# A change to a kernel

A Trainium2 kernel in raw Bass. Each change is traced through the code before it is run; then its result is given, and at the end why.

## The inputs

From the reference program:

~~~python
D_MODEL = 1024
BATCH = 1
SEQ = 512
DEPTH = 1
GRID_W = 64
CTX_LEN = 256
D_MIX = D_MODEL
GLA_WIDTH = D_MIX // 2
GLA_HEADS = 4
GLA_DV = GLA_WIDTH // GLA_HEADS
GLA_DK = GLA_DV // 2
GLA_QK = GLA_HEADS * GLA_DK
GLA_LOWRANK = 16
GLA_TAU = 16.0
GLA_CHUNK = 64
SC_WIDTH = D_MIX - GLA_WIDTH
D_FF = 2816
EPS = 1e-6
COL_K = 0
COL_V = COL_K + GLA_QK
COL_AF = COL_V + GLA_WIDTH
COL_AB = COL_AF + GLA_LOWRANK
COL_Q = COL_AB + GLA_LOWRANK
COL_OG = COL_Q + GLA_QK
COL_SB = COL_OG + GLA_WIDTH
COL_SC = COL_SB + SC_WIDTH
COL_SX = COL_SC + SC_WIDTH
D_IN = COL_SX + SC_WIDTH
POOL_WINDOWS = (2, 4, 8, 16)
N_POOL_GROUPS = len(POOL_WINDOWS)
POOL_WIDTH = D_MODEL
POOL_GROUP = POOL_WIDTH // N_POOL_GROUPS
HEAD_DIM = 64
N_Q_HEADS = D_MODEL // HEAD_DIM
N_KV_HEADS = 2
GQA_GROUP = N_Q_HEADS // N_KV_HEADS
WINDOW = 128
BLOCK = 128
ROPE_DIM = HEAD_DIM // 4
ROPE_THETA = 500000.0
Q_WIDTH = N_Q_HEADS * HEAD_DIM
KV_WIDTH = N_KV_HEADS * HEAD_DIM
CONV_WIDTH = 3
def setup_inputs(seed=0):
    out = dict(first_inputs(seed))
    for name, value in second_inputs(seed + 1).items():
        if name != "x":
            out[name + "_2"] = value
    return out
def setup_inputs(seed=0):
    import zlib
    import numpy as np
    out = dict(_drawn_inputs(seed))
    spreads = {}
    factors = {'b_af': 3.888,
     'b_ab': 5.084,
     'g_head': 3.786,
     'b_sc': 8.0,
     'b_cf': 8.0,
     'attn_norm_2': 2.886,
     'b_gate_2': 3.86,
     'q_norm_2': 8.0,
     'k_norm_2': 8.0,
     'sinks_2': 52.571,
     'conv_b_2': 5.133,
     'ffn_norm_2': 3.351}
    for name, (base, spread) in spreads.items():
        noise = np.random.default_rng([zlib.crc32(name.encode()), seed]).standard_normal(out[name].shape)
        drawn = base * np.exp(spread * noise) if base else spread * noise
        out[name] = jnp.asarray(drawn.astype(out[name].dtype))
    for name, factor in factors.items():
        out[name] = (out[name] * factor).astype(out[name].dtype)
    return out
~~~

## The kernel

This version passes the check below. Parts that the changes do not touch are left out, as marked.

~~~python
import concourse.bass as bass
from concourse import mybir
from contextlib import ExitStack
import numpy as np
F32 = mybir.dt.float32
F32R = mybir.dt.float32r
I32 = mybir.dt.int32
ALU = mybir.AluOpType
ACT = mybir.ActivationFunctionType
AX = mybir.AxisListType
P = 128
D = 1024
T = 512
TC = 256
KT = D // P
EPS = 1e-6
GH, DK, DV = 4, 64, 128
TAU = 16.0
CHUNKS = T // P
# ... lines 20 to 22 left out
GRID = 64
ROWS = T // GRID
QH, HD = 16, 64
KV = 2
NQK = QH + KV
HALF_ROPE = 8
BLOCKS = T // P
POOL_WINDOWS = (2, 4, 8, 16)
COL_K, COL_V, COL_AF, COL_Q, COL_OG = 0, 256, 768, 800, 1056
# ... lines 32 to 34 left out
PAR_ROWS = [("b_ada", 48), ("g_pre_mix", 8), ("g_post_mix", 8), ("g_pre_ffn", 8), ("g_post_ffn", 8),
# ... lines 36 to 40 left out
for _name, _n in PAR_ROWS:
    if _name:
        PAR[_name] = _at
    _at += _n
PAR_TILES = -(-_at // P)
# ... lines 46 to 52 stand in the diff
LEVELS = [64, 32, 16, 8, 4, 2, 1]
def shape_constants():
    c = np.zeros((P, CONST_COLS), np.float32)
    put = lambda name, a: c.__setitem__((slice(None), slice(CONST[name], CONST[name] + a.shape[-1])), a)
    i = np.arange(P)
# ... lines 58 to 64 left out
    band = (k[None, :] <= i[:, None] + P) & (i[:, None] + P - k[None, :] < P)
    put("band", np.where(band, 0.0, -1e30))
    s = np.where(i < DK, 1.0 / TAU, -1.0 / TAU)[:, None]
    put("sign", s)
    put("nsign", -s)
    put("eps", np.full((P, 1), EPS))
# ... lines 71 to 76 stand in the diff
    put("inv_count", np.broadcast_to(n, (P, n.size)))
    return c
def shape_masks():
    i = np.arange(P)
# ... lines 81 to 85 left out
    for _ in range(3):
# ... lines 87 to 90 left out
class Order:
    def __init__(self, engine, semaphore):
        self.engine, self.semaphore, self.count, self.loop = engine, semaphore, 0, None
    def done(self, instruction):
        instruction.then_inc(self.semaphore, 1)
        self.count += 1
# ... lines 97 to 103 left out
def build_program(nc, a, out):
    ctx = ExitStack()
    scope = [ctx]
    def sb(name, shape, dt=F32):
        return scope[-1].enter_context(nc.sbuf_tensor(name, shape, dt))
    held = [0]
    def region(kb, *groups):
        made = {}
        for group in groups:
            with ExitStack() as g:
                used = 0
                for name, shape, dt in group:
                    made[name] = g.enter_context(nc.sbuf_tensor(name, shape, dt))
                    used += int(np.prod(shape[1:])) * (1 if dt == mybir.dt.uint8 else 4)
                assert used <= kb * 1024, (group[0][0], used / 1024)
        held[0] += 1
        sb(f"region_{held[0]}", [P, kb * 256])
        return made
    xT = sb("xT", [P, KT, T])
    cst = sb("cst", [P, CONST_COLS])
    masks = sb("masks", [P, len(LEVELS), P], I32)
    par = sb("par", [P, PAR_TILES * P])
# ... lines 126 to 132 stand in the diff
    dec = sb("dec", [P, GH, ALL_CHUNKS])
    small = sb("small", [P, 96])
    head_eps = sb("head_eps", [P, BLOCKS])
    token_root, token_rinv = sb("token_root", [P, 7, 4]), sb("token_rinv", [P, 7, 4])
    head_root, head_rinv = sb("head_root", [P, CHUNKS, GH]), sb("head_rinv", [P, CHUNKS, GH])
    head_norms = sb("head_norms", [P, 2, HD])
    sinks = sb("sinks", [P, QH])
    positions = sb("positions", [P, BLOCKS], I32)
# ... lines 141 to 143 left out
    H = region(32, [("h_hi", [P, KT, T], F32R), ("h_lo", [P, KT, T], F32R)], [("result", [P, BLOCKS, D], F32)],
               [("mo2", [P, KT, T], F32)])
    h_hi, h_lo, result, mo2 = H["h_hi"], H["h_lo"], H["result"], H["mo2"]
    N = region(14, [("norm_sq", [P, 2, T], F32), ("norm_acc", [P, T], F32), ("norm_root", [P, T], F32),
# ... lines 148 to 152 left out
    M = {}
    with ExitStack() as mix1:
# ... lines 155 to 157 left out
        M |= region(44, [("ada_first", [P, 5, KT, 2 * P], F32)],
                    [("p1", [P, GH, T], F32), ("p2", [P, GH, T], F32), ("G", [P, ALL_CHUNKS, 512], F32),
                     ("SS", [P, CHUNKS, 512], F32), ("ada", [P, 2, 2, 512], F32)],
                    [("yg_hi", [P, 4, T], F32R), ("yg_lo", [P, 4, T], F32R), ("og", [P, GH, T], F32)])
        M |= region(2, [("ada_acc_0", [P, 512], F32)])
        M |= region(24, [("x_tok", [P, ALL_CHUNKS, D], F32)],
# ... lines 164 to 170 stand in the diff
        scope.append(ffn1)
        M |= region(88, [("f_hi", [P, FT, T], F32R), ("f_lo", [P, FT, T], F32R)])
        M |= region(8, [("f_acc", [P, 2, T], F32), ("f_act", [P, 2, T], F32)])
# ... lines 174 to 185 left out
    norm_sq, norm_acc, norm_root, norm_rinv, norm_t, g_e, g_z, g_att, g_qe, ada_acc_1, kd, v2, pt_sb, o_tok = N.values()
    hc_hi, hc_lo, ys_hi, ys_lo, p1, p2, yg_hi, yg_lo = (M[k] for k in (
        "hc_hi", "hc_lo", "ys_hi", "ys_lo", "p1", "p2", "yg_hi", "yg_lo"))
    x_tok, v_tok, B, mo, G, og, SS, ctxT, k_ctx, s_tmp, oT, ada = (M[k] for k in (
# ... lines 190 to 196 stand in the diff
    ps = ctx.enter_context(nc.psum_tensor("ps", [P, 8, 512], F32))
    def const(name, n=1, rows=P):
        return cst[0:rows, CONST[name]:CONST[name] + n]
    def column(name, i=0, n=1):
        return par[:, bass.ds(PAR[name] + i, n)]
# ... lines 202 to 210 stand in the diff
    sems = {}
    def S(name):
        if name not in sems:
            sems[name] = ctx.enter_context(nc.semaphore(name))
        return sems[name]
    def columns(w, first):
        return lambda i: (w[0:D, bass.ds(first + P * i, P)].rearrange("(k p) m -> p k m", p=P), KT)
# ... lines 218 to 228 left out
    w_in, w_in2 = a["w_in"], a["w_in_2"]
# ... lines 230 to 247 left out
    FIRST, at = {}, 0
    for name, n, _, _ in PHASES:
# ... lines 250 to 252 left out
    ADA_PAIRS, FIRST_SLOTS = 8, 5
    ADA_PIECES = 32
    raw_loaded = [S(f"raw_loaded_{s}") for s in range(4)]
    ada_first_loaded = [S(f"ada_first_loaded_{s}") for s in range(FIRST_SLOTS)]
# ... lines 257 to 262 left out
        return range(0, PIECE_SLOTS) if u == 3 else range(min(4 * u - 11, ADA_PIECES), min(4 * u - 7, ADA_PIECES)) if u > 3 else ()
    def load_par_rows(engine, half):
        engine.wait_ge(S("rows_cleared"), 1)
# ... lines 266 to 271 stand in the diff
    TILED = [3]
    ADDS = {0: 7, 1: 7, 2: 6, 4: 6, 5: 7, 6: 7}
    def added(k, n):
# ... lines 275 to 281 left out
    HEAD_PARTS = [slice(0, QH // 2), slice(QH // 2, QH), slice(QH, NQK)]
# ... lines 283 to 306 left out
    def _(sp):
        def load_unit(u, slot, source):
            src, n = source
            if not isinstance(u, int) or u >= 4:
                sp.wait_ge(S("lo_split"), u - 3)
            used = n * src.shape[-1]
            sp.dma_start(raw[:, slot, 0:used].rearrange("p (k m) -> p k m", k=n), src).then_inc(raw_loaded[slot], 16)
        def load_ada(n):
            if n >= PIECE_SLOTS:
                sp.wait_ge(S("ada_added"), 2 * (n - PIECE_SLOTS) + 2)
# ... lines 317 to 332 stand in the diff
                if period == 1:
                    return source(turn * 4 + r)
# ... lines 335 to 345 stand in the diff
                    for r in range(12):
                        load_unit(turn * 12 + (u0 + r), (u0 + r) % 4, source(turn * 4 + r // 3, r % 3))
                continue
# ... lines 349 to 354 left out
        for n, (k0, k1, t0, t1) in enumerate(OUT_GROUPS):
            sp.wait_ge(S("result_copied"), n + 1)
            cols = slice(k0 * P, k1 * P)
            sp.dma_start(out[t0 * P:(t1 + 1) * P, cols].rearrange("(t p) d -> p t d", p=P), result[:, t0:t1 + 1, cols])\
                .then_inc(S("stored"), 16)
        sp.wait_ge(S("stored"), 16 * len(OUT_GROUPS))
    @block.gpsimd
    def _(pool):
        HEAD_COLUMNS = 16
        def split(u, slot, loads):
# ... lines 365 to 368 left out
            pool.tensor_tensor(w_hi[:, slot % 2, 0:HEAD_COLUMNS], few, const("ones", HEAD_COLUMNS), ALU.mult).then_inc(S("hi_split"), 1)
            pool.tensor_scalar(w_hi[:, slot % 2, HEAD_COLUMNS:], raw[:, slot, HEAD_COLUMNS:], 1.0, 0.0, ALU.mult, ALU.add)\
                .then_inc(S("hi_split"), 1)
# ... lines 372 to 378 stand in the diff
                for u in range(first, first + 4):
                    split(turn * 4 + u, u % 4, turn * 16 + 16 * (u // 4 + 1))
            for u in range(first + 4 * turns, end):
                split(u, u % 4, 16 * (u // 4 + 1))
        def residual_odd():
            for m in range(1, KT, 2):
                pool.wait_ge(S("branch_normed"), m + 1)
                pool.tensor_tensor(xT[:, m, :], xT[:, m, :], norm_t[:, 1, :], ALU.add).then_inc(S("x_ready_pool"), 1)
# ... lines 387 to 398 left out
    def _(pe):
# ... lines 400 to 405 left out
        def channels(dst, slot, hi, lo, tiles=range(KT), first=0, last=KT - 1):
            for k in tiles:
                mm = triple(dst, w_hi[:, slot, k * P:(k + 1) * P], w_lo[:, slot, k * P:(k + 1) * P],
                            hi[:, k, :], lo[:, k, :], k == first, k == last)
            return mm
        def tokens(dst, slot, hi, lo, k, k_unit, width, t, first, last):
# ... lines 412 to 420 stand in the diff
                        continue
                    if n == 0:
                        pe.wait_ge(*h_done(i, k))
                    elif k == 0:
                        wait_unit(u + 1)
# ... lines 426 to 436 stand in the diff
            if chunk == 0:
                pe.wait_ge(S("proj_copied"), 8)
            for i in range(4):
                mm = nc.tensor.matmul(ps[:, 1, 4 * chunk + i:4 * chunk + i + 1], ada_acc[chunk % 2][:, i * P:(i + 1) * P],
                                      const("ones"), start=True, stop=True)
            mm.then_inc(S("ada_out"), 1)
# ... lines 443 to 450 stand in the diff
                for t in range(n // P):
                    mm = nc.tensor.matmul(ps[:, stat_bank(k), t:t + 1], norm_sq[:, (KT - 1) % 2, t * P:(t + 1) * P], const("mean"),
                                          start=False, stop=True, skip_group_check=True)
            mm.then_inc(S("norm_ss"), 1)
        def spread(k, n, done):
            pe.wait_ge(S("norm_inverted"), SUMMED.index(k) + 1)
            for t in range(n // P):
                mm = nc.tensor.matmul(ps[:, stat_bank(k), t * P:(t + 1) * P], token_rinv[:, k, t:t + 1].broadcast_to([P, P]),
                                      const("ident", P), start=True, stop=True)
            mm.then_inc(S(done), 1)
        def sum_tiles(k, bank_free):
            pe.wait_ge(*bank_free)
            for m in range(KT):
# ... lines 464 to 509 stand in the diff
                pe.wait_ge(S("gw_loaded"), 64)
            if c >= 2:
                pe.wait_ge(S("gate_min"), c - 1)
            nc.tensor.matmul(ps[:, 4 + c % 2, :], al[:, c * P:(c + 1) * P], gw[:, :], start=True, stop=True)\
# ... lines 514 to 525 left out
        def of_ctx(u, bank):
            for k in range(KT):
                if u == 0:
# ... lines 529 to 536 stand in the diff
        for c in range(3):
            gates(c)
        wait_unit(2)
        channels(ps[:, 0, :], 0, h_hi, h_lo)
# ... lines 541 to 543 left out
        pe.wait_ge(S("mod_ready"), 1)
        pe.wait_ge(S("norm_scaled"), 2 * KT)
        for u in (3, 4):
            wait_unit(u)
            channels(ps[:, 3 + u, :], u % 2, h_hi, h_lo).then_inc(S("units_done"), 1)
# ... lines 549 to 565 left out
        def branch(tile, part):
            n, half = part // 2, part % 2
            u = FIRST["branch"] + 4 * tile + n
            if half == 0:
# ... lines 570 to 574 left out
                elif n == 1:
                    pe.wait_ge(S("mod_ready"), 2)
# ... lines 577 to 607 left out
        def level(c, n):
# ... lines 609 to 611 left out
            pe.wait_ge(S("z_ready"), 2 * step + 2)
            if step >= 1:
# ... lines 614 to 621 stand in the diff
            mm.then_inc(S("level_mm"), 1)
        def diagonal(c):
# ... lines 624 to 629 left out
        def outputs(c):
            pe.wait_ge(S("att_taken"), taken(LV * c + LV - 1))
            pe.wait_ge(S("qe_ready"), 2 * (c + 1))
            pe.wait_ge(S("states_done"), CHUNKS)
            for h in range(GH):
                cols = slice(h * P, (h + 1) * P)
# ... lines 636 to 649 left out
        def out_tile(name, m, hi, lo, ready):
# ... lines 651 to 654 left out
            for k in range(4):
                if m == 0:
                    pe.wait_ge(S("y_ready"), ready + k + 1)
                at = k * 256 + (m % 2) * P
# ... lines 659 to 664 left out
        for c in range(CHUNKS):
            for n in range(LV):
# ... lines 667 to 669 left out
                elif n >= 2:
                    if n == 2:
                        pe.wait_ge(S("branch_act"), 2 * CHUNKS)
                        pe.wait_ge(S("branch_dve"), 3 * CHUNKS)
# ... lines 674 to 687 left out
        pe.wait_ge(S("head_scaled"), CHUNKS)
# ... lines 689 to 694 left out
        sum_tiles(3, (S("rinv_ready"), 3))
        def ffn(i, up, down, modulation, between):
# ... lines 697 to 701 left out
            for r in (2, 3):
# ... lines 703 to 708 left out
                channels(ps[:, r, :], (f + r) % 2, h_hi, h_lo).then_inc(S("units_done"), 1)
# ... lines 710 to 737 left out
        def token_units(name, n_k, width, bank, first_wait, after=lambda i: None):
# ... lines 739 to 771 left out
        def turn_heads(n):
# ... lines 773 to 776 left out
            for r in range(4):
                src = qkv[:, n // 2, (4 * (n % 2) + r) * P:(4 * (n % 2) + r + 1) * P] if n < 8 else \
                    kd[:, r, (n - 8) * P:(n - 7) * P]
                mm = nc.tensor.transpose(ps[:, 2 + n % 2, r * P:(r + 1) * P], src, const("ident", P))
# ... lines 781 to 803 left out
        for i in range(2):
            u = FIRST["wpool"] + i
            wait_unit(u)
            for n in range(4):
# ... lines 808 to 811 left out
                for kk in range(2):
                    at = ((g % 2) * 2 + kk) * 256 + m * P
# ... lines 814 to 818 left out
        def scores(s):
# ... lines 820 to 825 left out
            for i in range(4):
                h = 4 * g + i
                rows = slice((h % 2) * HD, (h % 2) * HD + HD)
                dst = ps[:, 2 + i % 2, (i // 2) * 256 + (0 if n else P):(i // 2) * 256 + 256]
# ... lines 830 to 832 left out
        def turn_probs(s):
# ... lines 834 to 841 left out
            for i in range(4):
                for half in halves(n):
                    at = (i % 2) * 256 + half * P
# ... lines 845 to 848 left out
        def weigh(s):
# ... lines 850 to 853 left out
            for i in range(4):
                h = 4 * g + i
                for half in halves(n):
                    at = (i % 2) * 256 + half * P
# ... lines 858 to 904 left out
                mm = nc.tensor.transpose(ps[:, OUT_BANKS[n], r * P:(r + 1) * P], xT[:, k, t * P:(t + 1) * P], const("ident", P))
# ... lines 906 to 915 left out
    @block.scalar
    def _(act):
# ... lines 918 to 928 stand in the diff
                elif k - 1 in SUMMED:
                    act.wait_ge(S("norm_added"), added(k - 1, ADDS[k - 1]))
# ... lines 931 to 939 stand in the diff
        def load_sqrt(i):
            activate(small[:, 82 + i:83 + i], const("one"), ACT.Sqrt).then_inc(S("sqrt_loaded"), 1)
        def root(k, n=T):
            act.wait_ge(S("norm_ss"), k + 1)
            if k in TILED:
                activate(norm_root[:, :], ps[:, 7, :], ACT.Sqrt, bias=const("eps")).then_inc(S("norm_rooted"), 1)
                return
            activate(token_root[:, k, 0:n // P], ps[:, stat_bank(k), 0:n // P], ACT.Sqrt, bias=const("eps")).then_inc(S("norm_rooted"), 1)
        def shifted(i, m, dst, shift, n=T):
            act.wait_ge(S("norm_scaled"), KT * i + m + 1)
            activate(dst[:, m, :], normed(m)[:, 0:n], ACT.Identity, bias=shift(m)).then_inc(S("h_hi_ready"), 1)
# ... lines 951 to 985 stand in the diff
        def copy_k(j):
            act.wait_ge(S("units_done"), FIRST["k"] + j + 1)
            bank = 2 - 2 * j
            for i in range(2):
                activate(p2[0:DK, 2 * j + i, :], ps[i * DK:(i + 1) * DK, bank, :], ACT.Copy).then_inc(S("proj_copied"), 1)
                activate(k_ctx[0:DK, 2 * j + i, :], ps[i * DK:(i + 1) * DK, bank + 1, 0:TC], ACT.Copy).then_inc(S("proj_copied"), 1)
# ... lines 992 to 995 left out
        activate(al[0:32, 0:T], ps[0:32, 0, :], ACT.Copy).then_inc(S("low_copied"), 1)
        activate(al[0:32, T:T + TC], ps[0:32, 1, 0:TC], ACT.Copy).then_inc(S("low_copied"), 1)
# ... lines 998 to 1004 left out
        for f, kw in ((ACT.Exp, {"scale": -1.0}), (ACT.Ln, {"bias": const("one")})):
# ... lines 1006 to 1011 left out
            order.wait()
# ... lines 1013 to 1026 left out
        for c in range(ALL_CHUNKS):
            activate(v_tok[:, c, :], ps[:, 2 + c, :], ACT.Copy).then_inc(S("v_copied"), 1)
        for n in range(ALL_CHUNKS):
# ... lines 1030 to 1038 left out
            activate((g_qe, g_att)[n % 2][:, :], ps[:, 4 + 3 * (n % 2), :], ACT.Copy).then_inc(S("ket_copied"), 1)
        def exp_level(step):
# ... lines 1041 to 1044 left out
            activate(e[:, :, 1, :], e[:, :, 1, :], ACT.Exp, scale=const("sign")).then_inc(S("e_ready"), 1)
            activate(e[:, :, 0, :], e[:, :, 0, :], ACT.Exp, scale=const("nsign")).then_inc(S("e_ready"), 1)
# ... lines 1047 to 1053 left out
        def branch_in(i):
# ... lines 1055 to 1062 left out
            activate(c_sc[:, :], ps[:, 2, :], ACT.Copy).then_inc(S("branch_act"), 1)
# ... lines 1064 to 1069 left out
        def branch_hi(i):
            act.wait_ge(S("branch_dve"), 3 * i + 3)
            activate(ys_hi[:, i, :], c_acc[:, :], ACT.Copy).then_inc(S("y_hi_ready"), 1)
# ... lines 1073 to 1165 left out
        def head_squares(i):
            cols = HEAD_PARTS[i]
            cols = slice(cols.start * HD, cols.stop * HD)
# ... lines 1169 to 1177 left out
        for n, (name, cols) in enumerate((("q2a", slice(0, 512)), ("q2b", slice(512, 1024)))):
# ... lines 1179 to 1200 left out
        def turned(n):
            act.wait_ge(S("q_turned"), n + 1)
            if n < 8:
                activate(qT[:, 4 * (n % 2):4 * (n % 2) + 4, (n // 2) * P:(n // 2 + 1) * P],
                         ps[:, 2 + n % 2, :].rearrange("p (k t) -> p k t", k=4), ACT.Copy).then_inc(S("qT_copied"), 1)
            else:
                activate(kT[:, n - 8, :], ps[:, 2 + n % 2, :], ACT.Copy).then_inc(S("qT_copied"), 1)
# ... lines 1208 to 1243 left out
        def copy_probs(s):
# ... lines 1245 to 1247 left out
            for i in range(2):
                act.wait_ge(S("probs_turned"), 2 * s + i + 1)
                v = lambda t: t.rearrange("p (h c t) -> p h c t", h=2, c=2)[:, :, (0 if n else 1):, :]
                activate(v(pt_sb[:, i, :]), v(ps[:, 4 + i, :]), ACT.Copy).then_inc(S("pt_copied"), 1)
# ... lines 1252 to 1266 left out
        for k in range(KT):
# ... lines 1268 to 1271 left out
            activate(y2_hi[:, k, :], qT[:, k, :], ACT.Copy).then_inc(S("y2_hi_ready"), 1)
        load_sqrt(1)
        for m in range(KT):
            act.wait_ge(*x_done(2, m))
            activate(h_hi[:, m, :], xT[:, m, :], ACT.Copy, scale=column("ffn_norm_2", m)).then_inc(S("h_hi_ready"), 1)
            square(6, m, lambda m: xT[:, m, :], lambda m: act.wait_ge(*x_done(2, m)))
# ... lines 1278 to 1280 left out
        for n, (k0, k1, t0, t1) in enumerate(OUT_GROUPS):
            act.wait_ge(S("result_turned"), n + 1)
            used = (k1 - k0) * (t1 + 1 - t0) * P
            activate(result[:, t0:t1 + 1, k0 * P:k1 * P], ps[:, OUT_BANKS[n], 0:used].rearrange("p (t d) -> p t d", t=t1 + 1 - t0),
                     ACT.Copy).then_inc(S("result_copied"), 1)
    @block.vector
# ... lines 1287 to 1307 stand in the diff
        def add_square(k, m, n):
# ... lines 1309 to 1316 stand in the diff
                vec.reciprocal(norm_rinv[:, :], norm_root[:, :]).then_inc(S("rinv_ready"), 1)
                return
            vec.reciprocal(token_rinv[:, k, 0:n // P], token_root[:, k, 0:n // P]).then_inc(S("norm_inverted"), 1)
        def scaled(i, m, src, scale, n, rinv):
            if m >= 4:
                dve.wait_ge(*h_done(i, m - 4))
            elif i == 1:
                dve.wait_ge(*h_done(0, m + 4))
            vec.scalar_tensor_tensor(normed(m)[:, 0:n], src(m), scale(m), rinv, ALU.mult, ALU.mult)\
                .then_inc(S("norm_scaled"), 1)
        def low_part(i, m, hi, lo, shift, n=T):
            if i >= 2 and m % 2:
                return
            dve.wait_ge(S("h_hi_ready"), KT * i + m + 1)
            vec.scalar_tensor_tensor(lo[:, m, :], normed(m)[:, 0:n], shift(m), hi[:, m, :].bitcast(F32),
                                     ALU.add, ALU.subtract).then_inc(S("h_ready"), 1)
        def modulated(k, i, src, scale, shift, hi, lo, n=T):
            dve.wait_ge(S("rinv_ready"), k + 1)
            rinv = norm_rinv[:, :] if k in TILED else ps[:, stat_bank(k), 0:n]
            for m in range(KT):
                scaled(i, m, src, scale, n, rinv)
                if m >= 1:
# ... lines 1339 to 1350 stand in the diff
            if i == 0:
# ... lines 1352 to 1358 stand in the diff
            dve.wait_ge(ada_loaded[n % PIECE_SLOTS], 16 * (n // PIECE_SLOTS + 1))
            chunk = n // 4
            acc = ada_acc[chunk % 2][:, :]
# ... lines 1362 to 1372 left out
        def late_modulation():
            dve.wait_ge(S("ada_out"), 8)
            order.done(vec.tensor_tensor(mod[:, 16:48, 0], ps[:, 1, 0:32], column("b_ada", 16, 32), ALU.add))
            order.wait()
            order.done(vec.tensor_tensor(gate_out[:, 0, :], mod[:, 16:24, 0], column("g_post_mix", 0, KT), ALU.mult))
            order.done(vec.tensor_tensor(gate_out[:, 1, :], mod[:, 40:48, 0], column("g_post_ffn", 0, KT), ALU.mult))
            vec.scalar_tensor_tensor(scale_in[:, 2, :], mod[:, 32:40, 0], 1.0, column("g_pre_ffn", 0, KT), ALU.add, ALU.mult)\
                .then_inc(S("mod_ready"), 1)
# ... lines 1381 to 1385 left out
        vec.tensor_copy(p1[DK:P, :, :], p2[0:DK, :, :]).then_inc(S("p_copied"), 1)
        vec.tensor_copy(k_ctx[DK:P, :, :], k_ctx[0:DK, :, :]).then_inc(S("p_copied"), 1)
# ... lines 1388 to 1395 left out
        vec.tensor_copy(p2[DK:P, :, :], p1[0:DK, :, :]).then_inc(S("p_copied"), 1)
# ... lines 1397 to 1402 left out
        order.wait()
        dve.wait_ge(S("p_copied"), 3)
        def ke_offset(n, c):
            if n >= 2:
                dve.wait_ge(S("ke_ready"), n - 1)
            vec.tensor_tensor(g_e[:, n % 2, :].rearrange("p (h t) -> p h t", h=GH), Bc[:, :, c, :],
                              dec[:, :, c:c + 1].broadcast_to([P, GH, P]), ALU.subtract).then_inc(S("ke_offset"), 1)
# ... lines 1410 to 1458 left out
        def take(step):
# ... lines 1460 to 1466 left out
            for bank, side in ((4, 1), (5, 0)):
                dst = flat(g_att[:, :], n)[:, :, :, side, :]
                src = ps[:, bank, 0:256].rearrange("p (h b t) -> p h b t", h=GH, t=half)
# ... lines 1470 to 1491 left out
        def branch_taps(i):
            dve.wait_ge(S("conv_center"), i + 1)
            acc, p = (t[:, :].rearrange("p (r c) -> p r c", c=GRID) for t in (c_acc, c_p))
# ... lines 1495 to 1520 left out
        def advance(rows, dst, src, c):
            for h in range(GH):
                cols = slice(h * P, (h + 1) * P)
# ... lines 1524 to 1566 left out
        def gated_residual(k, r, gate, mo_tile, hs):
# ... lines 1568 to 1571 left out
            for m in range(KT + 1):
                if m < KT:
                    if m >= 2:
                        dve.wait_ge(*x_done(r, m - 2))
                    src = mo_tile if m == 0 else ps[:, m - 1, :]
# ... lines 1577 to 1588 left out
        def ffn_pair(i, up, j, s, n):
            acc = f_acc[:, s, :]
# ... lines 1591 to 1595 left out
            if i == 0:
# ... lines 1597 to 1599 left out
                for dr, dc in taps:
                    cut = lambda d, n: (slice(max(0, 1 - d), n - max(0, d - 1)), slice(max(0, d - 1), n - max(0, 1 - d)))
# ... lines 1602 to 1656 left out
        turned = 2 * HALF_ROPE
# ... lines 1658 to 1754 left out
        def maxima(s):
# ... lines 1756 to 1761 left out
            for i in range(4):
                h = 4 * g + i
                at = (i // 2) * 256
# ... lines 1765 to 1864 left out
~~~

## The check

Each version is built for the chip and then run in the instruction-level simulator with its race detector on. The run must end, and the outputs must be finite and agree with the reference within bounds. A version can fail by a data race, a semaphore race, a deadlock, NaN or inf, wrong values, a read of memory that it has not written, or a refusal by the build. The simulator fills memory that was never written with NaN and refuses most reads of bytes that still belong to an earlier tile. The race detector takes semaphore waits and drains, with what follows from them, as order. Queue order serves between TensorE's matmuls and transposes, except in the row-tile case below; on another engine it does not order a compute instruction's write after an earlier compute instruction's read, whatever the distance. It also counts as data races, when nothing orders them, two engines on one PSUM bank and 32-partition quadrant, reads included; two matmuls from different row tiles of one tiling mode into one bank and quadrant; and two Pool instructions in which different Q7 cores both read or both write the same 16 partitions, the cores being counted from each operand's start partition. A wait on an engine's compute instruction covers its earlier compute instructions. Most reads of SBUF or PSUM bytes last written under another tensor's name are refused, padding included.

## Change 1, to the kernel above

~~~diff
--- before.py
+++ after.py
@@ -46,7 +46,7 @@
 CONST = {}
 CONST_COLS = 0
 for _name, _n in [("ident", P), ("upto", P), ("from", P), ("ones", 16), ("mean", 1), ("head_mean", 1),
-                  ("band", 2 * P), ("sign", 1), ("nsign", 1), ("eps", 1), ("eps4", 1), ("one", 1), ("zero", 1), ("half_pi", 1), ("inv_freq", HALF_ROPE),
+                  ("band", 2 * P), ("sign", 1), ("nsign", 1), ("eps", 1), ("eps4", 1), ("one", 1), ("zero", 1), ("half_pi", 1), ("pick", 2), ("inv_freq", HALF_ROPE),
                   ("inv_count", 16 * len(POOL_WINDOWS))]:
     CONST[_name] = CONST_COLS
     CONST_COLS += _n
@@ -71,6 +71,7 @@
     put("eps4", np.full((P, 1), 4 * EPS))
     put("one", np.ones((P, 1)))
     put("half_pi", np.full((P, 1), np.pi / 2))
+    put("pick", (i[:, None] % 32 == np.arange(2)[None, :]) * 1.0)
     f = np.float32(500000.0) ** (-np.arange(0, 2 * HALF_ROPE, 2, dtype=np.float32) / np.float32(2 * HALF_ROPE))
     put("inv_freq", np.broadcast_to(f, (P, HALF_ROPE)))
     n = np.stack([1.0 / np.minimum(np.arange(16) + 1.0, w) for w in POOL_WINDOWS]).reshape(1, -1)
@@ -126,7 +127,7 @@
     raw = sb("raw", [P, 4, 1024])
     w_hi = sb("w_hi", [P, 2, 1024], F32R)
     w_lo = sb("w_lo", [P, 2, 1024], F32R)
-    cond = sb("cond", [P, KT, 2])
+    cond = sb("cond", [P, KT, 32])
     mod = sb("mod", [P, 48, 2])
     scale_in = sb("scale_in", [P, 3, KT])
     gate_out = sb("gate_out", [P, 2, KT])
@@ -164,7 +165,7 @@
                     [("v_tok", [P, ALL_CHUNKS, 512], F32), ("B", [P, GH, T + TC], F32)],
                     [("mo", [P, KT, T], F32)])
         M |= region(8, [("ctxT", [P, KT, TC], F32)], [("k_ctx", [P, GH, TC], F32), ("s_tmp", [P, 512], F32)], [("oT", [P, GH, T], F32)])
-        M |= region(6, [("par_rows", [P, PAR_TILES, P], F32)], [("al", [33, T + TC], F32), ("gw", [33, 512], F32)],
+        M |= region(6, [("par_rows", [P, PAR_TILES, P], F32), ("cond_rows", [P, P], F32)], [("al", [33, T + TC], F32), ("gw", [33, 512], F32)],
                     [("c_sc", [P, T], F32), ("c_p", [P, T], F32), ("c_acc", [P, T], F32)])
         scope.pop()
     with ExitStack() as ffn1:
@@ -190,7 +191,7 @@
         "x_tok", "v_tok", "B", "mo", "G", "og", "SS", "ctxT", "k_ctx", "s_tmp", "oT", "ada"))
     ada_first = M["ada_first"]
     ada_acc = (M["ada_acc_0"], ada_acc_1)
-    par_rows, al, gw, c_sc, c_p, c_acc = (M[k] for k in ("par_rows", "al", "gw", "c_sc", "c_p", "c_acc"))
+    par_rows, cond_rows, al, gw, c_sc, c_p, c_acc = (M[k] for k in ("par_rows", "cond_rows", "al", "gw", "c_sc", "c_p", "c_acc"))
     f_hi, f_lo, f_acc, f_act = (M[k] for k in ("f_hi", "f_lo", "f_acc", "f_act"))
     pl_hi, pl_lo, y2_hi, y2_lo, ya, qkv, rinv_2, ga, squares2, qT, kT, pw, rot, scores_sb = (M[k] for k in (
         "pl_hi", "pl_lo", "y2_hi", "y2_lo", "ya", "qkv", "rinv_2", "ga", "squares2", "qT", "kT", "pw", "rot", "scores_sb"))
@@ -202,9 +203,12 @@
     LV = len(LEVELS)
     def taken(step):
         return 2 * step + 2 + (step + 1) // LV
+    TURN_BANKS = [0, 1, 6, 7]
+    PAIR_ORDER = [4, 5, 6, 7, 0, 1, 2, 3]
+    PAIR_BANKS = {4: 2, 5: 2, 6: 4, 7: 4, 0: 5, 1: 5, 2: 4, 3: 4}
     STATE_ORDER = [CHUNKS, CHUNKS + 1, 0, 1, 2, 3]
     row = lambda name: a[name].rearrange("(r p) -> r p", p=P)
-    PAR_LOADS = [(n, 0, c, row(n)) for n, c in PAR_ROWS if n and n[:-2] not in ("w_cf", "conv_w_2")]
+    PAR_LOADS = [(n, 0, c, row(n)) for n, c in PAR_ROWS if n and n[:-2] not in ("w_cf", "conv_w_2") and n not in ("c", "c_ctx")]
     PAR_LOADS += [("w_cf_a", 0, 110, row("w_cf")[0:110, :]), ("w_cf_b", 0, 88, row("w_cf")[110:198, :]),
                   ("conv_w_2_a", 0, 88, row("conv_w_2")[0:88, :]), ("conv_w_2_b", 0, 44, row("conv_w_2")[88:132, :])]
     PAR_DMAS = len(PAR_LOADS)
@@ -266,6 +270,8 @@
         for name, first, n, src in PAR_LOADS[half::2]:
             r = PAR[name] + first
             engine.dma_start(par_rows[r % P:r % P + n, r // P, :], src).then_inc(S("par_loaded"), 16)
+    def squares_of(k):
+        return (norm_root, norm_rinv[:, 0:2 * TC].rearrange("p (i t) -> p i t", i=2)) if k == 1 else (norm_acc, norm_sq)
     def stat_bank(k):
         return {1: 6, 5: 0}.get(k, 7)
     SUMMED = [0, 1, 2, 4, 5, 6]
@@ -317,16 +323,22 @@
             chunk, k = n // 4, 2 * (n % 4)
             sp.dma_start(ada_slot(n), a["w_ada"][k * P:(k + 2) * P, 2048 + 512 * chunk:2560 + 512 * chunk]
                          .rearrange("(k p) m -> p k m", p=P)).then_inc(ada_loaded[n % PIECE_SLOTS], 16)
+        for i, name in enumerate(("c", "c_ctx")):
+            sp.dma_start(cond_rows[KT * i:KT * (i + 1), :], row(name)).then_inc(S("cond_loaded"), 16)
         for i in range(2):
             sp.dma_start(x_tok[:, 0:CHUNKS, 512 * i:512 * i + 512],
                          a["x"][:, 512 * i:512 * i + 512].rearrange("(t p) d -> p t d", p=P)).then_inc(S(f"x_loaded_{i}"), 16)
         sp.dma_start(x_tok[:, CHUNKS:, :], a["ctx"].rearrange("(t p) d -> p t d", p=P)).then_inc(S("ctx_loaded"), 16)
         load_par_rows(sp, 1)
-        for n in range(ADA_PAIRS):
-            if n >= FIRST_SLOTS:
-                sp.wait_ge(S("ada_first_used"), n - FIRST_SLOTS + 1)
-            sp.dma_start(ada_first[:, n % FIRST_SLOTS, :, :], a["w_ada"][:, n * 2 * P:(n + 1) * 2 * P]
-                         .rearrange("(k p) m -> p k m", p=P)).then_inc(ada_first_loaded[n % FIRST_SLOTS], 16)
+        for i, n in enumerate(PAIR_ORDER):
+            if i >= FIRST_SLOTS:
+                sp.wait_ge(S("ada_first_used"), i - FIRST_SLOTS + 1)
+            sp.dma_start(ada_first[:, i % FIRST_SLOTS, :, :], a["w_ada"][:, n * 2 * P:(n + 1) * 2 * P]
+                         .rearrange("(k p) m -> p k m", p=P)).then_inc(ada_first_loaded[i % FIRST_SLOTS], 16)
+            if i == 3:
+                load_unit(0, 0, columns(w_in, COL_AF)(0))
+            elif i == 5:
+                load_unit(1, 1, columns(w_in, COL_K)(0))
         for name, n, period, source in PHASES:
             u0 = FIRST[name]
             def cut(turn, r):
@@ -335,11 +347,19 @@
                 return source[r % period](turn * (4 // period) + r // period)
             if u0 + n <= FIRST["out_s"]:
                 for i in range(n):
-                    load_unit(u0 + i, (u0 + i) % 4, cut(i // 4, i % 4))
+                    if u0 + i >= 2:
+                        load_unit(u0 + i, (u0 + i) % 4, cut(i // 4, i % 4))
                     if u0 + i == 3:
-                        sp.wait_ge(S("ada_turned"), 1)
+                        sp.wait_ge(S("ada_turned"), 5)
                     for n_piece in pieces_after(u0 + i):
                         load_ada(n_piece)
+                    if u0 + i == 4:
+                        sp.dma_start(masks[:, :, :], a["masks"]).then_inc(S("masks_loaded"), 16)
+                        sp.dma_start(head_norms[:, 0, :], a["q_norm_2"].partition_broadcast(P)).then_inc(S("heads_loaded"), 16)
+                        sp.dma_start(head_norms[:, 1, :], a["k_norm_2"].partition_broadcast(P)).then_inc(S("heads_loaded"), 16)
+                        sp.dma_start(sinks[:, :], a["sinks_2"].partition_broadcast(P)).then_inc(S("heads_loaded"), 16)
+                        with nc.allow_non_contiguous_dma(reason="512 positions, tokens on partitions"):
+                            sp.dma_start(positions[:, :], a["positions_2"].rearrange("(t p) -> p t", p=P)).then_inc(S("heads_loaded"), 16)
                 continue
             if n == DOWN_UNITS:
                 with sp.Fori(0, DOWN_UNITS // 12) as turn:
@@ -372,7 +392,7 @@
             pool.wait_ge(S("hi_split"), u * 2 + 2)
             pool.tensor_tensor(w_lo[:, slot % 2, :], raw[:, slot, :], w_hi[:, slot % 2, :].bitcast(F32),
                                ALU.subtract).then_inc(S("lo_split"), 1)
-        pool.wait_ge(S("consts_loaded"), 16)
+        pool.wait_ge(S("consts_loaded"), 32)
         def stream(first, end):
             turns = (end - first) // 4
             with pool.Fori(0, turns) as turn:
@@ -412,9 +432,10 @@
             return triple(dst, hi[:, k, t * P:(t + 1) * P], lo[:, k, t * P:(t + 1) * P],
                           w_hi[:, slot, k_unit * width:(k_unit + 1) * width],
                           w_lo[:, slot, k_unit * width:(k_unit + 1) * width], first, last)
-        def two_units(u, i, banks):
+        def two_units(u, i, banks, before=lambda at: None):
             wait_unit(u)
             for at in range(KT + 4):
+                before(at)
                 for n in range(2):
                     k = at - 4 * n
                     if at >= 8 and n == 0 or k < 0 or k >= KT:
@@ -426,11 +447,13 @@
                     mm = channels(ps[:, banks[n], :], (u + n) % 2, h_hi, h_lo, [k])
                     if k == KT - 1:
                         yield mm
-        def ada_pair(n):
-            pe.wait_ge(ada_first_loaded[n % FIRST_SLOTS], 16 * (n // FIRST_SLOTS + 1))
+        def ada_pair(i):
+            n = PAIR_ORDER[i]
+            pe.wait_ge(ada_first_loaded[i % FIRST_SLOTS], 16 * (i // FIRST_SLOTS + 1))
             for t in range(KT):
-                mm = nc.tensor.matmul(ps[0:2, 2 + n // 2, (n % 2) * 256:(n % 2) * 256 + 256], cond[:, t, :],
-                                      ada_first[:, n % FIRST_SLOTS, t, :], start=(t == 0), stop=(t == KT - 1))
+                j = t % 4
+                mm = nc.tensor.matmul(ps[32 * j:32 * j + 32, PAIR_BANKS[n], (n % 2) * 256:(n % 2) * 256 + 256], cond[:, t, :],
+                                      ada_first[:, i % FIRST_SLOTS, t, :], start=(t < 4), stop=(t >= 4), skip_group_check=True)
             mm.then_inc(S("ada_first_used"), 1)
         def ada_sum(chunk):
             pe.wait_ge(S("ada_added"), 8 * chunk + 8)
@@ -443,8 +466,9 @@
         def sum_squares(k, n):
             pe.wait_ge(S("norm_added"), added(k, ADDS[k]))
             whole = ADDS[k] == KT - 1
+            acc = squares_of(k)[0]
             for t in range(n // P):
-                mm = nc.tensor.matmul(ps[:, stat_bank(k), t:t + 1], norm_acc[:, t * P:(t + 1) * P], const("mean"),
+                mm = nc.tensor.matmul(ps[:, stat_bank(k), t:t + 1], acc[:, t * P:(t + 1) * P], const("mean"),
                                       start=(t == 0), stop=whole, skip_group_check=True)
             if not whole:
                 pe.wait_ge(S("norm_squared"), KT * k + KT)
@@ -464,46 +488,67 @@
                 pe.wait_ge(S("norm_squared"), KT * k + m + 1)
                 nc.tensor.matmul(ps[:, 7, :], const("mean").broadcast_to([P, P]), norm_sq[:, m % 2, :], start=(m == 0), stop=(m == KT - 1))\
                     .then_inc(S("norm_ss" if m == KT - 1 else "square_used"), 1)
-        pe.wait_ge(S("consts_loaded"), 16)
-        for n in range(14):
-            if n in (0, 4):
-                pe.wait_ge(S(f"x_loaded_{n // 4}"), 16)
-            elif n == 8:
-                pe.wait_ge(S("par_loaded"), PAR_DMAS * 16)
-            elif n == 10:
-                pe.wait_ge(S("ctx_loaded"), 16)
-            if n >= 6:
-                pe.wait_ge(S("turned_out"), n - 5)
-            for r in range(4):
-                if n < 8:
-                    src = x_tok[:, r, n * P:(n + 1) * P]
-                elif n < 10:
-                    if r == 3:
-                        continue
-                    src = par_rows[:, 3 * (n - 8) + r, :]
-                else:
-                    k = 2 * (n - 10) + r // 2
-                    src = x_tok[:, CHUNKS + r % 2, k * P:(k + 1) * P]
-                mm = nc.tensor.transpose(ps[:, n % 6, r * P:(r + 1) * P], src, const("ident", P))
-            mm.then_inc(S("turned"), 1)
+        def turn_inputs(ns):
+            for n in ns:
+                if n in (0, 4):
+                    pe.wait_ge(S(f"x_loaded_{n // 4}"), 16)
+                elif n == 8:
+                    pe.wait_ge(S("ctx_loaded"), 16)
+                elif n == 12:
+                    pe.wait_ge(S("par_loaded"), PAR_DMAS * 16)
+                if n >= 12:
+                    pe.wait_ge(S("ctx_turned"), n - 11)
+                elif n >= 4:
+                    pe.wait_ge(S("turned_out"), n - 3)
+                for r in range(4):
+                    if n < 8:
+                        src = x_tok[:, r, n * P:(n + 1) * P]
+                    elif n >= 12:
+                        if r == 3:
+                            continue
+                        src = par_rows[:, 3 * (n - 12) + r, :]
+                    else:
+                        k = 2 * (n - 8) + r // 2
+                        src = x_tok[:, CHUNKS + r % 2, k * P:(k + 1) * P]
+                    mm = nc.tensor.transpose(ps[:, TURN_BANKS[n % 4], r * P:(r + 1) * P], src, const("ident", P))
+                mm.then_inc(S("turned"), 1)
+        def turn_row(i):
+            pe.wait_ge(S("ada_rows"), i + 1)
+            if i == 2:
+                pe.wait_ge(S("mod_ready"), 1)
+            elif i > 2:
+                pe.wait_ge(S("shift_ready"), i - 2)
+            tiles = range(8 + 4 * i, 12 + 4 * i) if i < 2 else range(2 * (i - 2), 2 * (i - 2) + 2)
+            for r, m in enumerate(tiles):
+                mm = nc.tensor.matmul(ps[:, 3, 2 * m:2 * m + 2], v_tok[:, i, r * P:(r + 1) * P], const("pick", 2), start=True, stop=True)
+            if i >= 1:
+                mm.then_inc(S("ada_turned"), 1)
+        pe.wait_ge(S("consts_loaded"), 32)
+        pe.wait_ge(S("cond_loaded"), 32)
+        nc.tensor.transpose(ps[:, 5, 0:2 * KT], cond_rows[0:2 * KT, :], cst[0:2 * KT, CONST["ident"]:CONST["ident"] + 2 * KT])\
+            .then_inc(S("cond_turned"), 1)
+        turn_inputs(range(12))
         pe.wait_ge(S("cond_ready"), 2)
-        pe.wait_ge(S("turned_out"), 14)
-        for n in range(ADA_PAIRS):
-            ada_pair(n)
-            if n == 3:
-                sum_squares(0, T)
-            elif n == 4:
-                spread(0, T, "rinv_ready")
-            elif n == 5:
-                sum_squares(1, TC)
-            elif n == 6:
-                spread(1, TC, "rinv_ready")
-        for m in range(16):
-            if m % 4 == 0:
-                pe.wait_ge(S("ada_rows"), m // 4 + 1)
-            mm = nc.tensor.matmul(ps[:, 2, 2 * m:2 * m + 2], v_tok[0:2, m // 4, (m % 4) * P:(m % 4 + 1) * P],
-                                  cst[0:2, CONST["ident"]:CONST["ident"] + 2], start=True, stop=True)
-        mm.then_inc(S("ada_turned"), 1)
+        ada_pair(0)
+        ada_pair(1)
+        turn_inputs(range(12, 14))
+        pe.wait_ge(S("ctx_turned"), 4)
+        sum_squares(0, T)
+        turn_row(0)
+        ada_pair(2)
+        spread(0, T, "rinv_ready")
+        ada_pair(3)
+        sum_squares(1, TC)
+        turn_row(1)
+        spread(1, TC, "rinv_ready")
+        ada_pair(4)
+        turn_row(2)
+        ada_pair(5)
+        turn_row(3)
+        def late_pairs(at):
+            if at in (2, 4):
+                ada_pair(5 + at // 2)
+                turn_row(3 + at // 2)
         def gates(c):
             if c == 0:
                 pe.wait_ge(S("low_copied"), 2)
@@ -529,8 +574,8 @@
                     pe.wait_ge(*h_done(1, k))
                 mm = channels(ps[:, bank, 0:TC], u % 2, hc_hi, hc_lo, [k])
             mm.then_inc(S("units_done"), 1)
-        pe.wait_ge(S("turned_out"), 14)
-        for _ in two_units(0, 0, (0, 2)):
+        pe.wait_ge(S("turned_out"), 10)
+        for _ in two_units(0, 0, (0, 2), late_pairs):
             pass
         of_ctx(0, 1)
         of_ctx(1, 3)
@@ -614,8 +659,8 @@
                 pe.wait_ge(S("att_taken"), taken(step - 1))
             else:
                 pe.wait_ge(S("state_read"), ALL_CHUNKS)
-            for bank, at, half_at in ((4, 0, 1), (5, DK, 0)):
-                for h in range(GH):
+            for h in range(GH):
+                for bank, at, half_at in ((4, 0, 1), (5, DK, 0)):
                     zh = z[at:at + DK, h, :]
                     rhs = zh.rearrange("p (b s t) -> p b s t", s=2, t=half)[:, :, half_at, :]
                     mm = nc.tensor.matmul(ps[:, bank, h * 64:(h + 1) * 64], zh, rhs, start=True, stop=True)
@@ -918,11 +963,12 @@
         order = Order(act, S("scalar_order"))
         def activate(*args, **kw):
             return nc.scalar.activation(*args, **kw)
-        act.dma_start(cst[:, :], a["consts"]).then_inc(S("consts_loaded"), 16)
-        load_par_rows(act, 0)
+        act.dma_start(cst[:, 0:P], a["consts"][:, 0:P]).then_inc(S("consts_loaded"), 16)
+        act.dma_start(cst[:, P:], a["consts"][:, P:]).then_inc(S("consts_loaded"), 16)
         def square(k, m, src, wait, n=T):
             wait(m)
-            dst = norm_sq[:, m % 2, 0:n]
+            acc, buffers = squares_of(k)
+            dst = buffers[:, m % 2, 0:n]
             if k in TILED:
                 if m >= 2:
                     act.wait_ge(S("square_used"), 7 * TILED.index(k) + m - 1)
@@ -931,9 +977,9 @@
                 else:
                     act.wait_ge(S("norm_ss"), k)
             elif m == 0:
-                if k >= 1:
+                if k >= 2:
                     act.wait_ge(S("norm_ss"), k)
-                dst = norm_acc[:, 0:n]
+                dst = acc[:, 0:n]
             elif m >= 3:
                 act.wait_ge(S("norm_added"), added(k, m - 2))
             activate(dst, src(m), ACT.Square).then_inc(S("norm_squared"), 1)
@@ -951,35 +997,36 @@
             if i == 2 and m % 2:
                 act.wait_ge(S("h_hi_ready"), KT * i + m + 1)
                 activate(normed(m), normed(m), ACT.Identity, bias=shift(m)).then_inc(S("shifted"), 1)
-        x_square = lambda m: square(0, m, lambda m: xT[:, m, :], lambda m: act.wait_ge(S("turned_out"), m + 1))
-        for m in range(3):
-            x_square(m)
-        act.wait_ge(S("turned_out"), 10)
-        activate(cond[:, :, 0], column("c", 0, KT), ACT.Silu).then_inc(S("cond_ready"), 1)
-        activate(cond[:, :, 1], column("c_ctx", 0, KT), ACT.Silu).then_inc(S("cond_ready"), 1)
-        for m in range(3, KT):
-            x_square(m)
+        act.wait_ge(S("cond_cleared"), 1)
+        act.wait_ge(S("cond_turned"), 1)
+        for i in range(2):
+            activate(cond[:, :, i], ps[:, 5, KT * i:KT * (i + 1)], ACT.Silu).then_inc(S("cond_ready"), 1)
+        load_par_rows(act, 0)
+        def copy_row(i):
+            act.wait_ge(S("ada_first_used"), 2 * i + 2 if i < 2 else i + 3)
+            bank, cols = ((2, slice(0, 512)), (4, slice(0, 512)), (5, slice(0, 256)), (5, slice(256, 512)),
+                          (4, slice(0, 256)), (4, slice(256, 512)))[i]
+            activate(v_tok[:, i, 0:cols.stop - cols.start], ps[:, bank, cols], ACT.Copy).then_inc(S("ada_rows"), 1)
         for m in range(KT):
-            square(1, m, lambda m: ctxT[:, m, :], lambda m: act.wait_ge(S("turned_out"), 10 + m // 2 + 1), TC)
-            if m == 2:
-                root(0)
+            square(0, m, lambda m: xT[:, m, :], lambda m: act.wait_ge(S("turned_out"), m + 1))
+        for i in range(4):
+            act.wait_ge(S("turned"), 9 + i)
+            activate(ctxT[:, 2 * i:2 * i + 2, :].rearrange("p k t -> p (k t)"), ps[:, TURN_BANKS[i], :], ACT.Copy).then_inc(S("ctx_turned"), 1)
+        for m in range(KT):
+            square(1, m, lambda m: ctxT[:, m, :], lambda m: act.wait_ge(S("ctx_turned"), m // 2 + 1), TC)
+        root(0)
+        copy_row(0)
+        copy_row(1)
         root(1, TC)
-        for i in range(4):
-            act.wait_ge(S("ada_first_used"), 2 * i + 2)
-            activate(v_tok[0:2, i, :], ps[0:2, 2 + i, :], ACT.Copy).then_inc(S("ada_rows"), 1)
         act.wait_ge(S("gw_cleared"), 2)
         gwv = gw[:, :].rearrange("r (h d e) -> r h d e", h=GH, d=2)
         for d, (w, b) in enumerate((("w_af", "b_af"), ("w_ab", "b_ab"))):
             act.dma_start(gwv[16 * d:16 * d + 16, :, d, :], a[w].rearrange("r (h e) -> r h e", h=GH)).then_inc(S("gw_loaded"), 16)
             act.dma_start(gwv[32:33, :, d, :], a[b].rearrange("(r h e) -> r h e", r=1, h=GH)).then_inc(S("gw_loaded"), 16)
-        act.dma_start(masks[:, :, :], a["masks"]).then_inc(S("masks_loaded"), 16)
-        act.dma_start(head_norms[:, 0, :], a["q_norm_2"].partition_broadcast(P)).then_inc(S("heads_loaded"), 16)
-        act.dma_start(head_norms[:, 1, :], a["k_norm_2"].partition_broadcast(P)).then_inc(S("heads_loaded"), 16)
-        act.dma_start(sinks[:, :], a["sinks_2"].partition_broadcast(P)).then_inc(S("heads_loaded"), 16)
-        with nc.allow_non_contiguous_dma(reason="512 positions, tokens on partitions"):
-            act.dma_start(positions[:, :], a["positions_2"].rearrange("(t p) -> p t", p=P)).then_inc(S("heads_loaded"), 16)
-        act.wait_ge(S("mod_ready"), 1)
         for m in range(KT):
+            if m % 2 == 0:
+                copy_row(2 + m // 2)
+                act.wait_ge(S("shift_ready"), m // 2 + 1)
             shifted(0, m, h_hi, lambda m: mod[:, m, 0:1])
         for m in range(KT):
             shifted(1, m, hc_hi, lambda m: mod[:, m, 1:2], TC)
@@ -1287,21 +1334,20 @@
     def _(dve):
         order = Order(dve, S("vector_order"))
         vec = nc.vector
+        vec.memset(cond[:, :, :], 0.0).then_inc(S("cond_cleared"), 1)
         vec.memset(par_rows[:, :, :], 0.0).then_inc(S("rows_cleared"), 1)
         vec.memset(small[:, 80:81], 0.0).then_inc(S("f_hi_ready"), 2)
         vec.memset(small[:, 81:82], 0.0).then_inc(S("f_ready"), 2)
-        for n in range(14):
+        def turned_out(n):
             dve.wait_ge(S("turned"), n + 1)
+            bank = TURN_BANKS[n % 4]
             if n < 8:
-                dst, src = xT[:, n, :], ps[:, n % 6, :]
-            elif n < 10:
-                dst, src = par[:, 3 * (n - 8) * P:3 * (n - 7) * P], ps[:, n % 6, 0:3 * P]
+                dst, src = xT[:, n, :], ps[:, bank, :]
             else:
-                dst, src = ctxT[:, 2 * (n - 10):2 * (n - 10) + 2, :].rearrange("p k t -> p (k t)"), ps[:, n % 6, :]
+                dst, src = par[:, 3 * (n - 12) * P:3 * (n - 11) * P], ps[:, bank, 0:3 * P]
             vec.tensor_copy(dst, src).then_inc(S("turned_out"), 1)
-            if n == 9:
-                vec.memset(gw[:, :], 0.0).then_inc(S("gw_cleared"), 1)
-                vec.memset(al[32:33, :], 1.0).then_inc(S("gw_cleared"), 1)
+        for n in range(8):
+            turned_out(n)
         def add_squares(k, n=T):
             for m in range(1, ADDS[k] + 1):
                 add_square(k, m, n)
@@ -1309,8 +1355,8 @@
             dve.wait_ge(S("norm_squared"), KT * k + m + 1)
             if m >= 2:
                 dve.wait_ge(S("norm_added"), added(k, m - 1))
-            vec.tensor_tensor(norm_acc[:, 0:n], norm_acc[:, 0:n], norm_sq[:, m % 2, 0:n], ALU.add)\
-                .then_inc(S("norm_added"), 1)
+            acc, buffers = squares_of(k)
+            vec.tensor_tensor(acc[:, 0:n], acc[:, 0:n], buffers[:, m % 2, 0:n], ALU.add).then_inc(S("norm_added"), 1)
         def invert(k, n=T):
             dve.wait_ge(S("norm_rooted"), k + 1)
             if k in TILED:
@@ -1339,12 +1385,19 @@
                     low_part(i, m - 1, hi, lo, shift, n)
             low_part(i, KT - 1, hi, lo, shift, n)
         add_squares(0)
+        for n in range(12, 14):
+            turned_out(n)
+        vec.memset(gw[:, :], 0.0).then_inc(S("gw_cleared"), 1)
+        vec.memset(al[32:33, :], 1.0).then_inc(S("gw_cleared"), 1)
+        add_squares(1, TC)
         invert(0)
-        add_squares(1, TC)
         invert(1, TC)
+        def add_bias(tiles):
+            return vec.tensor_tensor(mod[:, tiles, :], ps[:, 3, 2 * tiles.start:2 * tiles.stop].rearrange("p (m i) -> p m i", i=2),
+                                     column("b_ada", tiles.start, tiles.stop - tiles.start).unsqueeze(2)
+                                     .broadcast_to([P, tiles.stop - tiles.start, 2]), ALU.add)
         dve.wait_ge(S("ada_turned"), 1)
-        order.done(vec.tensor_tensor(mod[:, 0:16, :], ps[:, 2, 0:32].rearrange("p (m i) -> p m i", i=2),
-                                     column("b_ada", 0, 16).unsqueeze(2).broadcast_to([P, 16, 2]), ALU.add))
+        order.done(add_bias(slice(8, 16)))
         order.wait()
         for i in range(2):
             ins = vec.scalar_tensor_tensor(scale_in[:, i, :], mod[:, 8:16, i], 1.0, column("g_pre_mix", 0, KT), ALU.add, ALU.mult)
@@ -1352,7 +1405,17 @@
                 order.done(ins)
         ins.then_inc(S("mod_ready"), 1)
         dve.wait_ge(S("mod_ready"), 1)
-        modulated(0, 0, lambda m: xT[:, m, :], lambda m: scale_in[:, 0, m:m + 1], lambda m: mod[:, m, 0:1], h_hi, h_lo)
+        dve.wait_ge(S("rinv_ready"), 1)
+        x_scaled = lambda m: scaled(0, m, lambda m: xT[:, m, :], lambda m: scale_in[:, 0, m:m + 1], T, ps[:, stat_bank(0), :])
+        for m in range(4):
+            x_scaled(m)
+        for m in range(KT):
+            if m % 2 == 0:
+                dve.wait_ge(S("ada_turned"), m // 2 + 2)
+                add_bias(slice(m, m + 2)).then_inc(S("shift_ready"), 1)
+            low_part(0, m, h_hi, h_lo, lambda m: mod[:, m, 0:1])
+            if m < 4:
+                x_scaled(m + 4)
         modulated(1, 1, lambda m: ctxT[:, m, :], lambda m: scale_in[:, 1, m:m + 1], lambda m: mod[:, m, 1:2], hc_hi, hc_lo, TC)
         gate_min = B[:, :, :].rearrange("p h t -> p (h t)").rearrange("p (c n) -> p c n", c=ALL_CHUNKS)
         def ada_piece(n):
~~~

### Trace

1. Inventory in diff order.
 - CONST gains `pick` (2 columns).
 - `cond` widens to [P, KT, 32].
 - `cond_rows` joins the 6 KiB region.
 - TURN_BANKS, PAIR_ORDER and PAIR_BANKS are new; c and c_ctx leave PAR_LOADS.
 - `squares_of` gives k=1 the buffers norm_root and norm_rinv.
 - SP reorders the pairs, loads units 0 and 1 early, waits `ada_turned` 5, and takes over the masks/heads loads.
 - `consts_loaded` becomes 32; `two_units` gets a hook; `ada_pair` spreads over four column tiles.
 - The transposes split into `turn_inputs`; `turn_row` is new on bank 3; `level` swaps its loops.
 - Act gains the ctxT copies and `copy_row`.
 - DVE gains the `cond` memset, `add_bias` and `shift_ready`.

2. Condition vector. SP loads 8+8 rows, and PE waits `cond_loaded` 32 and `consts_loaded` 32, each the full sum of two DMAs. The transpose reads cond_rows[0:16] with a 16x16 identity into ps[:, 5, 0:16]. Act waits `cond_cleared` and `cond_turned`, then writes columns 0 and 1 of `cond`. Columns 2 to 31 hold the memset's zeros, so no NaN enters the 32-column stationary operand. PE waits `cond_ready` 2 before any pair.

3. Does `cond_rows` collide with gw? par_rows takes 6*512 = 3072 bytes and cond_rows 512, in all 3584 of 6144. gw starts at byte 3072 and overlaps cond_rows. The gw memset follows `turned_out(13)`, which waits `turned` 14; that PE increment comes after both the cond_rows transpose and the par_rows transposes. Ordered. The rows left by c and c_ctx in par_rows stay zero from the memset, and the printed readers of those columns are gone.

4. Transposes. n=0..3 use banks 0,1,6,7 fresh. n=4..7 wait `turned_out` 1..4; n=8 (bank 0, last n=4) waits 5; n=11 (bank 7, last n=7) waits 8. n=12 and 13 (banks 0, 1) wait `ctx_turned` 1, 2, set by Act's copies of n=8, 9. Act's copy i waits `turned` 9+i, which is n=8+i. DVE takes n=0..7, then 12 and 13, for 10 increments, and PE waits 10 before unit 0 enters bank 0. Any use of `turned_out` in omitted lines cannot be seen.

5. Statistics. k=0 uses norm_acc and norm_sq, k=1 norm_root and norm_rinv, so dropping the `norm_ss` wait at k=1, m=0 exposes nothing. With k=1, m=3 writes slot 1 after added(1,1), the add that read m=1. `norm_added` runs 7 then 7 on DVE, and `norm_squared` 8 then 8 on Act. sum_squares(0) writes bank 7 after `ctx_turned` 4; sum_squares(1) writes bank 6, freed by the same wait. At k=2, m=0 Act waits `norm_ss` 2, covering PE's read of norm_acc.

6. `ada_pair` arithmetic. t=0..3 start quadrants 0..3 and t=4..7 add into them. Each start clears only its own quadrant of the bank, per the Trainium skill's PSUM page. The second pair in a bank clears bits of a finished half, not its data. Contraction is over all 128 partitions, so these are column tiles, not row tiles. The skill's TensorE page allows output starts at 0/32/64/96, so partition 96 is legal. `pick` sums partitions p with p%32 equal to the column: four partials, correct for both vectors.

7. Which pairs feed which tiles? Pairs 4,5 cover columns 1024..1535 (tiles 8..11, row 0); pairs 6,7 tiles 12..15 (row 1); pair 0 tiles 0,1 (row 2); pair 3 tiles 6,7 (row 5). The formulas in `turn_row` and the tuple in `copy_row` agree. `copy_row(2)` waits `ada_first_used` 5 and row 5 waits 8, matching positions 4 and 7.

8. Bank races around the copies. Row 2 is read from bank 5 while pair 1 would write bank 5, but `turn_row(2)` waits `ada_rows` 3 before `ada_pair(5)`. Bank 4 for pair 2 follows `ada_rows` 2. Bank 5's Silu reads end before pair 0 through `cond_ready`. Bank 3: `turn_row(2)` waits `mod_ready` 1, rows 3..5 wait `shift_ready` 1..3, so no DVE read overlaps. The last add_bias(6:8) precedes low_part(0,6) on DVE, and PE waits for h of tile 6 inside unit 0 before of_ctx(1,3) enters bank 3.

9. v_tok over x_tok: Act's first v_tok write follows its wait for `turned` 12, after all x_tok reads. All 128 partitions are written, since every quadrant holds 32 rows; row index 5 fits ALL_CHUNKS = 6, and short rows are read only in their first 256 columns.

10. Could the interleaving deadlock? PE: row 0 needs Act's copy_row(0), after squares(1) and root(0); squares(1) need DVE's adds, which follow turned_out 12, 13, already issued by PE. root(1) needs `norm_ss` 2, which PE sets before `turn_row(1)`; copy_row(1) needs only 4 pairs. spread(1) then gets root(1) and invert(1).
 Late part: PE at=0,1 needs h tiles 0,1, served by `shift_ready` 1. DVE at m=2 needs `ada_turned` 3, which is `turn_row(3)`, needing Act's copy_row(3) after shifting tiles 0,1. At at=2 row 4 needs copy_row(4), after Act shifted tiles 2,3 under `shift_ready` 2. At at=4 row 5 needs copy_row(5), after tiles 4,5 under `shift_ready` 3, from DVE m=4 and `ada_turned` 4. No cycle. `ada_turned` totals 5 (rows 1..5), as SP expects; pairs at i=5..7 wait `ada_first_used` 1..3, and the early unit loads wait on nothing.

11. DVE reads mod just after add_bias with no direct wait. low_part(0,m) waits `h_hi_ready` m+1, which Act gives only after `shift_ready`, so the write has completed. x_scaled(m+4) reuses normed(m) after its wait on h of tile m. The body of `normed` is omitted; whichever norm buffers it names, their earlier reads ended before `ada_turned` 1. Act's second-stream shifts follow `shift_ready` 4.

12. SP's early units: COL_AF gives the low-rank product for bank 0, read as ps[0:32, 0], and COL_K the k product for bank 2, read by copy_k(0). SP's `ada_turned` 5 comes after the last ada_first read, so the later pieces may overwrite that region.

13. `level`: bank 4 always takes partitions 0..63 and bank 5 partitions 64..127, so no two row tiles share a bank; the counted matmul is still last in issue order, and matmuls complete in that order.

14. Space grows by 960 bytes for `cond` and 8 for constants per partition; the total cannot be formed here.

15. Weighing: no fault was found. The riskiest new access is bank 3, shared by PE row turns and DVE bias adds, closed by `pe.wait_ge(S("mod_ready"), 1)` for row 2, with `pe.wait_ge(S("shift_ready"), i - 2)` in the later rows. Remaining doubt lies in omitted lines and the space total. The forecast is a pass.

Verdict before the run: it passes the check (chance of passing: 83 in 100).

### Result

The version passed the check. It also gave the right result on a Trainium2 chip.

## Why change 1 passed

A near version failed with a data race:

~~~text
PsumBankConflict: PSUM bank conflict (core 0): PE WRITE(ps) and the earlier DVE READ(ps) both use PSUM bank 3, partitions 0-31, and nothing orders them: the earlier instruction is DVE instruction #33 and engine PE is only synchronized with DVE instructions through #32.
Prior Instruction I-7235 : DVE TensorTensor wait:S[ada_turned]>=1 out=[dt.float32@mod_set+16:[[96, 128], [1, 16]]] in=[dt.float32@ps_set+1552:[[4096, 128], [1, 16]], dt.float32@par_set+8:[[768, 128], [1, 8], [0, 2]]] op=AluOpType.add  update:S[vector_order]++1
[cut]
~~~

From that version to this one:

~~~diff
--- before.py
+++ after.py
@@ -515,4 +515,8 @@
         def turn_row(i):
             pe.wait_ge(S("ada_rows"), i + 1)
+            if i == 2:
+                pe.wait_ge(S("mod_ready"), 1)
+            elif i > 2:
+                pe.wait_ge(S("shift_ready"), i - 2)
             tiles = range(8 + 4 * i, 12 + 4 * i) if i < 2 else range(2 * (i - 2), 2 * (i - 2) + 2)
             for r, m in enumerate(tiles):
~~~

The place most easily broken is PSUM bank 3. PE writes the transposed modulation rows there in `turn_row`, while DVE reads earlier columns of the same bank in `add_bias`. Two engines may not use one bank and 32-partition quadrant unordered, even on different columns; the message applies that rule, and the Trainium skill's PSUM page states the hazard for the chip.

The near version's `turn_row` waited only on `ada_rows`, an Act count whose first three values, up to the one that `turn_row(2)` takes, do not depend on any DVE bias add; the later values already follow Act's own `shift_ready` waits. Its message names DVE #33, reading from `ps_set+1552`: bank 3 starts at 1536, so the read begins at column 16, `add_bias(slice(8, 16))`. Counting the printed DVE instructions, #32 is `invert(1, TC)`, which PE knows through `spread(1, ...)`. The message does not name the PE write; it is likely `turn_row(2)`, the next bank 3 write after the one that raised `ada_turned` to 1.

Here `pe.wait_ge(S("mod_ready"), 1)` orders it: `mod_ready` is raised by a DVE instruction after #33. For later rows, `pe.wait_ge(S("shift_ready"), i - 2)` waits for the preceding `add_bias(slice(m, m + 2))`. Neither wait closes a cycle: DVE raises `shift_ready` 1 after `ada_turned` 2, which `turn_row(2)` gives.

The trace in hindsight. Step 8 decided it: it named bank 3 and the `mod_ready` and `shift_ready` waits that the near version lacked; step 10 found no cycle, though it did not trace the `mod_ready` wait. Steps 4, 8 and 11 touch left-out lines (other uses of `turned_out`, `h_done`, the body of `normed`), and step 14 left the space total open. The pass settles those doubts for this version in the build and the simulator, and the chip run gave the right result.

To carry over. When small results of successive matmuls share one PSUM bank and another engine reads them between the writes, check that each later write waits on that reader's completion, even where the columns differ, and that this wait does not feed back into what the reader needs.
